# A change to a kernel

A Trainium2 kernel in Tile. Each change is traced through the code before it is run; then its result is given, and at the end why.

## The inputs

From the reference program:

~~~python
D_MODEL = 1024
BATCH = 1
SEQ = 256
DEPTH = 2
BRANCH_WIDTH = 512
N_BRANCHES = 3
SWA_Q_HEADS = 8
SWA_KV_HEADS = 2
SWA_GROUP = SWA_Q_HEADS // SWA_KV_HEADS
SWA_HEAD_DIM = BRANCH_WIDTH // SWA_Q_HEADS
WINDOW = 128
N_BUCKETS = 32
MAX_DISTANCE = 128
CONV_CHANNELS = BRANCH_WIDTH
CONV_WIDTH = 31
MLA_HEADS = 8
MLA_Q_RANK = 256
MLA_KV_RANK = 128
MLA_NOPE_DIM = 64
MLA_ROPE_DIM = 32
MLA_V_DIM = BRANCH_WIDTH // MLA_HEADS
ROPE_THETA = 10000.0
Q_BLOCK = 128
D_FF = 4 * D_MODEL
EPS = 1e-6
NEG_INF = -1e30
IN_SPLIT_SIZES = (
    SWA_Q_HEADS * SWA_HEAD_DIM,
    SWA_KV_HEADS * SWA_HEAD_DIM,
    SWA_KV_HEADS * SWA_HEAD_DIM,
    2 * CONV_CHANNELS,
    MLA_Q_RANK,
    MLA_KV_RANK,
    MLA_ROPE_DIM,
    N_BRANCHES * D_MODEL,
)
IN_COLS = sum(IN_SPLIT_SIZES)
IN_SPLIT_POINTS = tuple(sum(IN_SPLIT_SIZES[: i + 1]) for i in range(len(IN_SPLIT_SIZES) - 1))
GRID_W = 64
CTX_LEN = 256
RET_HEADS = 4
RET_DK = 128
RET_DV = 128
RET_CHUNK = 128
NA_HEADS = 8
def setup_inputs(seed=0):
    out = dict(first_inputs(seed))
    for name, value in second_inputs(seed + 1).items():
        if name != "x":
            out[name + "_2"] = value
    return out
def setup_inputs(seed=0):
    import zlib
    import numpy as np
    out = dict(_drawn_inputs(seed))
    spreads = {}
    factors = {'swa_sinks': 7.705,
     'g_q_norm': 8.0,
     'g_kv_norm': 4.817,
     'b_dw': 2.871,
     'b_conv_ln': 5.753,
     'ctx_2': 3.421,
     'b_mod_2': 5.042,
     'ab_log_decay_2': 28.64,
     'ab_rpb_2': 64.0,
     'pool_scale_2': 5.812,
     'moe_b_r1_2': 40.706,
     'moe_b_r2_2': 46.406}
    for name, (base, spread) in spreads.items():
        noise = np.random.default_rng([zlib.crc32(name.encode()), seed]).standard_normal(out[name].shape)
        drawn = base * np.exp(spread * noise) if base else spread * noise
        out[name] = jnp.asarray(drawn.astype(out[name].dtype))
    for name, factor in factors.items():
        out[name] = (out[name] * factor).astype(out[name].dtype)
    return out
~~~

## The kernel

This version passes the check below. Parts that the changes do not touch are left out, as marked.

~~~python
import math
from contextlib import ExitStack
import numpy as np
import concourse.bass as bass
import concourse.tile as tile
from concourse import mybir
F32 = mybir.dt.float32
F32R = mybir.dt.float32r
BF16 = mybir.dt.bfloat16
U32 = mybir.dt.uint32
I32 = mybir.dt.int32
AF = mybir.ActivationFunctionType
# ... lines 13 to 43 left out
def consts_k():
    return [("ident", np.eye(128)), ("ones", np.ones((128, 128)))]
# ... lines 46 to 52 left out
def pack(items):
    off, parts, o = {}, [], 0
    for n, a in items:
# ... lines 56 to 58 left out
        parts.append(a.astype(np.float32) if a.dtype != np.float32 else a)
# ... lines 60 to 97 left out
def consts_m():
# ... lines 99 to 103 left out
    ws = np.clip(q - 8, 0, 48)[:, None]
    ok = (k[None, :] >= ws) & (k[None, :] < ws + 16)
# ... lines 106 to 113 left out
def pool_bands():
    s = np.arange(256)[:, None]
    bands = []
    for w in (2, 4, 8, 16):
        lo, hi, r = pool_counts(w)
        m = np.where((s >= lo) & (s < hi), r, 0.0) - (s == np.arange(256))
        bands.append(np.stack([m[:128, :136], m[128:, 120:]]))
# ... lines 121 to 141 left out
                                                     np.asarray(i["moe_b_r2_2"])[l].reshape(-1)])) for l in range(2)], 1)),
    ]
PB_W = [("modsel", 8), ("cvec", 16), ("bmod", 96), ("lng", 32), ("lnb", 32), ("ldec", 8), ("psc", 8), ("br", 80)]
def host_b(i):
    out = {}
    out["wmod"] = np.ascontiguousarray(i["w_mod_2"])
    out["pB"] = pack(params_b(i))[1]
    out["cB"] = pack(consts_b())[1]
    out["cM"] = pack(consts_m())[1]
    out["ctxT"] = np.ascontiguousarray(np.asarray(i["ctx_2"])[0].T.reshape(8, 128, 256).transpose(1, 0, 2))
    out["wab"] = chunks(np.asarray(i["ab_w_in_2"])[0])
    out["wabo"] = chunks(np.asarray(i["ab_w_out_2"])[0])
    rpb = np.asarray(i["ab_rpb_2"])[0]
    w1 = np.asarray(i["moe_w_r1_2"])
    w2 = np.asarray(i["moe_w_r2_2"]).transpose(0, 2, 1, 3).reshape(2, D, 32)
    w = np.concatenate([w1, np.zeros_like(w1), w2], -1)
    out["wr"] = np.ascontiguousarray(w.reshape(2, 8, 128, 40).transpose(2, 0, 1, 3)).reshape(128, -1)
    out["lnout"] = np.stack([np.asarray(i["ln_g_2"])[1, 1], np.asarray(i["ln_b_2"])[1, 1]])
    out["cC"] = pack(consts_c())[1]
    out["cP"] = pack(pool_bands())[1]
    pw = np.asarray(i["pool_w_2"])[0]
    out["poolw"] = np.ascontiguousarray(pw.reshape(4, 2, 128, 256).transpose(2, 0, 1, 3)).reshape(128, 2048)
    out["wg"] = np.ascontiguousarray(i["moe_w_gate_2"])
    out["wu"] = np.ascontiguousarray(i["moe_w_up_2"])
    out["wdn2"] = np.ascontiguousarray(i["moe_w_down_2"])
    rpb = np.pad(rpb, ((0, 0), (0, 0), (48, 48)))
    rpb = np.stack([rpb[:, 7 - r:11 - r] for r in range(4)])
    out["rpb"] = np.ascontiguousarray(np.broadcast_to(rpb[:, :, :, None, :], (4, 8, 4, 64, 127)))
    return out
def params_a(i):
    return [
        ("gmix", cols128(i["g_mix"])),
        ("gmlp", cols128(i["g_mlp"])),
        ("gfin", cols128(i["g_final"])),
        ("sink", bcast(i["swa_sinks"])),
        ("gq", cols128(i["g_q_norm"])),
        ("gkv", cols128(i["g_kv_norm"])),
        ("taps", np.moveaxis(np.asarray(i["w_dw"]).reshape(2, 31, 4, 128), (3, 0, 2, 1), (0, 1, 2, 3))),
        ("bdw", cols128(i["b_dw"])),
        ("gcl", cols128(i["g_conv_ln"])),
        ("bcl", cols128(i["b_conv_ln"])),
    ]
PA_W = [("gmix", 16), ("gmlp", 16), ("gfin", 8), ("sink", 16), ("gq", 4), ("gkv", 2), ("taps", 248),
        ("bdw", 8), ("gcl", 8), ("bcl", 8)]
def host_a(i):
    w_in = np.asarray(i["w_in"])
    qs, ks, vs, us = w_in[:, :, :512], w_in[:, :, 512:640], w_in[:, :, 640:768], w_in[:, :, 768:1792]
    cq, ckv, kpe, gts = w_in[:, :, 1792:2048], w_in[:, :, 2048:2176], w_in[:, :, 2176:2208], w_in[:, :, 2208:]
    L = 2
    qp = qs.reshape(L, D, 2, 4, 64).transpose(0, 1, 3, 2, 4).reshape(L, D, 512)
    kpes = np.concatenate([kpe[..., 16:], kpe[..., :16]], -1)
    g1 = np.concatenate([ks, vs, ckv, kpe, kpe, kpes, kpes], -1)
    full = np.concatenate([us, g1, qp, gts], -1)
    out = {}
    out["win"] = np.stack([chunks(full[l]) for l in range(L)])
    out["wcq"] = np.ascontiguousarray(cq.reshape(L, 8, 128, 256).transpose(0, 2, 1, 3)).reshape(L, 128, 2048)
    wq = np.asarray(i["w_q_up"]).reshape(L, 2, 128, 8, 96)
    pe = wq[..., 64:]
    wq = np.concatenate([wq[..., :64], pe, pe[..., 16:], pe[..., :16]], -1)
    out["wqu"] = np.ascontiguousarray(wq.transpose(0, 2, 1, 3, 4)).reshape(L, 128, 2048)
    wkv = np.asarray(i["w_kv_up"]).reshape(L, 128, 8, 128)
    out["wkv"] = np.ascontiguousarray(np.concatenate(
        [wkv[..., :64].reshape(L, 128, 512), wkv[..., 64:].reshape(L, 128, 512)], -1))
    wb = np.asarray(i["w_branch"])
    wb0 = wb[:, 0].reshape(L, 2, 4, 64, D).transpose(0, 2, 1, 3, 4).reshape(L, 1, 512, D)
    wb = np.concatenate([wb0, wb[:, 1:]], 1)
    out["wbr"] = np.stack([np.concatenate([chunks(wb[l, n])[:, 0] for n in range(3)], 0) for l in range(L)])
    out["wout"] = np.stack([chunks(np.asarray(i["w_out"])[l]) for l in range(L)])
    wup = np.asarray(i["w_up"]).reshape(L, D, 8, 128, 4).transpose(0, 1, 2, 4, 3).reshape(L, D, 4096)
    out["wup"] = np.stack([chunks(wup[l]) for l in range(L)])
    out["wdn"] = np.ascontiguousarray(i["w_down"])
    out["xT"] = np.ascontiguousarray(np.asarray(i["x"])[0].T.reshape(8, 128, 256).transpose(1, 0, 2))
    out["pos"] = np.ascontiguousarray(np.asarray(i["positions"]).reshape(1, 256))
    out["pA"] = pack(params_a(i))[1]
    out["cA"] = pack(consts_a())[1]
    rel = np.asarray(i["rel_bias"])
    bcol = (np.arange(128) % 32)[:, None]
    gsel = np.arange(128)[:, None] // 32 == np.arange(4)[None, :]
    out["relc"] = pack([("rel", np.concatenate([rel] * 4, 0)), ("bcol", bcol), ("gsel", gsel)])[1]
    out["relc"] = np.ascontiguousarray(np.pad(out["relc"], ((0, 0), (0, 1))))
# ... lines 222 to 227 stand in the diff
    def __init__(self, tc, ctx, t, dbg=None):
        self.tc, self.nc, self.t, self.ctx = tc, tc.nc, t, ctx
        self.dbg = dbg or {}
    def dump(self, name, ap):
        if name in self.dbg:
            self.nc.sync.dma_start(self.dbg[name], ap)
    def pool(self, st, name, bufs=1, **kw):
        return st.enter_context(self.tc.tile_pool(name=name, bufs=bufs, reuse_waits="tile", **kw))
    def const(self, pool, items, name, key, eng=None):
        off, a = pack(items)
        c = pool.tile([128, a.shape[1]], F32, name=name)
        (eng or self.nc.scalar).dma_start(c, self.t[key])
        return lambda n: c[:, off[n][0]:off[n][0] + off[n][1]]
    def split(self, raw):
        nc = self.nc
        hi = self.whp.tile([128, 2048], F32R, name="wh")
        nc.scalar.copy(hi, raw)
        lo = self.wlp.tile([128, 2048], F32R, name="wl")
        nc.vector.tensor_sub(lo, raw, hi.bitcast(F32))
        return hi, lo
    def load_w(self, src, split=True):
        raw = self.wp.tile([128, 2048], F32, name="w")
        self.nc.sync.dma_start(raw, src)
        return self.split(raw) if split else raw
    def mm3(self, ps, wh, wl, xh, xl, start, stop):
        nc = self.nc
        nc.tensor.matmul(ps, wh, xh, start=start, stop=False, skip_group_check=True)
        nc.tensor.matmul(ps, wh, xl, start=False, stop=False, skip_group_check=True)
        nc.tensor.matmul(ps, wl, xh, start=False, stop=stop, skip_group_check=True)
    def mmt(self):
        return self.pmm.tile([128, 2, 256], F32, name="mm")
    def smt(self):
        return self.psm.tile([128, 512], F32, name="sm")
    @staticmethod
    def through(gen):
        while True:
            try:
                next(gen)
            except StopIteration as e:
                return e.value
    def proj(self, *a, **kw):
        return self.through(self.gproj(*a, **kw))
    def rows_proj(self, *a, **kw):
        return self.through(self.grows(*a, **kw))
    def gproj(self, srcs, x, blocks=4, width=512, kh=4, banks=None, k0=0, last=True):
        banks = banks or [self.mmt() for _ in range(blocks // 2)]
        for s, src in enumerate(srcs):
            wh, wl = self.load_w(src)
            wh = wh.rearrange("p (k c) -> p k c", c=width)
            wl = wl.rearrange("p (k c) -> p k c", c=width)
            for b in range(blocks):
                for k in range(kh):
                    kk = s * kh + k
                    cs = slice(b * 128, b * 128 + 128)
                    self.mm3(banks[b // 2][:, b % 2, :], wh[:, k, cs], wl[:, k, cs], x(0, kk), x(1, kk),
                             start=(k0 + kk == 0 and b % 2 == 0), stop=(last and kk == len(srcs) * kh - 1))
            yield
        return banks
    def grows(self, srcs, x):
        nc = self.nc
        banks = [self.mmt().rearrange("p a b -> p (a b)") for _ in range(2)]
        for s, src in enumerate(srcs):
            wh, wl = self.load_w(src)
            wh = wh.rearrange("p (k c) -> p k c", c=512)
            wl = wl.rearrange("p (k c) -> p k c", c=512)
            for b in range(2):
                tk = slice(b * 128, b * 128 + 128)
                for k in range(4):
                    kk = s * 4 + k
                    for n, (a, w) in enumerate(((0, wh), (0, wl), (1, wh))):
                        nc.tensor.matmul(banks[b], x(a, kk)[:, tk], w[:, k, :], start=(kk == 0 and n == 0),
                                         stop=(kk == 7 and n == 2), skip_group_check=True)
            yield
        return banks
    @staticmethod
    def b2(r, n=2):
        return r[:, None, :].to_broadcast([128, n, 256])
    def split_to(self, src, scale=None, hi=None, lo=None):
        nc = self.nc
        if scale is None:
# ... lines 308 to 312 left out
    def rsqrt(self, y, v, w, iters=3):
        nc = self.nc
        a = self.sp.tile([128, w], F32, name=f"rsq{w}")
        nc.vector.tensor_single_scalar(a.bitcast(I32), v.bitcast(I32), 1, op=ALU.logical_shift_right)
        nc.vector.tensor_scalar(y.bitcast(I32), a.bitcast(I32), -1, 0x5F3759DF, op0=ALU.mult, op1=ALU.add)
        for _ in range(iters):
# ... lines 319 to 322 left out
    def s256(self, name, bufs=1):
        return self.sp.tile([128, 256], F32, name=name, bufs=bufs)
    def setup(self):
# ... lines 326 to 334 left out
        self.ident, self.ones = ck("ident"), ck("ones")
    def open_ab(self):
# ... lines 337 to 341 left out
        self.sp = self.pool(st, "sp", 1)
# ... lines 343 to 357 left out
    def rope_tables(self):
# ... lines 359 to 362 left out
        pi = self.ring("ropep", (128, 256), I32)
        nc.scalar.dma_start(pi, self.t["pos"].broadcast_to([128, 256]))
        ws = self.ring("ropew", (128, 3, 256))
        pf, a, k = ws[:, 0, :], ws[:, 1, :], ws[:, 2, :]
# ... lines 367 to 384 left out
    def t5_bias(self):
# ... lines 386 to 388 left out
        pq = tp.tile([128, 2], I32, name="pq")
        nc.gpsimd.dma_start(pq, t["pos"].rearrange("o (b q) -> q (o b)", b=2), allow_slow_non_contiguous=True)
        pk = tp.tile([128, 256], I32, name="pk")
# ... lines 392 to 414 left out
        for i in range(3):
# ... lines 416 to 422 left out
            parts.append(bd.rearrange("p g h -> p (g h)"))
# ... lines 424 to 459 left out
        ps = self.smt()
# ... lines 461 to 471 left out
    def layer_a(self, l):
# ... lines 473 to 484 left out
        for banks, dst in zip(bu, (ua, ug)):
            for b, ps in enumerate(banks):
# ... lines 487 to 495 left out
        ps = self.smt()
        vr = self.sp.tile([128, 2, 128], F32, name="vr")
        for b in range(2):
            nc.tensor.transpose(ps[:, b * 128:(b + 1) * 128], vT[:, b * 128:(b + 1) * 128], self.ident)
# ... lines 500 to 508 left out
        ps = self.proj([t["wcq"][l]], xg, blocks=2, width=256, kh=8)[0]
# ... lines 510 to 512 left out
        for b, ps in enumerate(banks):
# ... lines 514 to 519 left out
        def gate(i):
            banks = self.proj([win[l, 4 + i, h] for h in range(2)], xg)
            g = self.a4("gate", *(("z", 2) if i < 2 else ("gate", 3)))
            for b, ps in enumerate(banks):
# ... lines 524 to 539 left out
        def branch(n):
            y = ys[n]
            for c in range(2):
                banks = self.proj([t["wbr"][l, 2 * n + c]], lambda part, k: y[part][:, k, :])
                g = gates[2 * n + c]
                for b, ps in enumerate(banks):
# ... lines 546 to 557 left out
        for _ in mods:
# ... lines 559 to 563 left out
        for c in range(2):
            banks = self.proj([t["wout"][l, c, h] for h in range(2)], lambda part, k: (zh, zl)[part][:, k, :])
            for b, ps in enumerate(banks):
# ... lines 567 to 583 left out
    def attend(self, qk, nkeys, scale, bias, sink, pv):
        nc = self.nc
        per = 512 // nkeys
        sm8 = lambda n: self.sp.tile([128, 8], F32, name=n, bufs=2)
        mx, nm, den, rd, es = sm8("mx"), sm8("nm"), sm8("den"), sm8("rd"), sm8("es")
        for g in range(2):
# ... lines 590 to 614 left out
            for kt in range(nkeys // 128):
                ps = self.smt()
                for i in range(4):
                    nc.tensor.transpose(ps[:, i * 128:(i + 1) * 128], pt[:, i, kt * 128:(kt + 1) * 128], self.ident)
                sb = self.ptp.tile([128, 4, 128], F32, name="PT")
                nc.scalar.copy(sb.rearrange("p a b -> p (a b)"), ps)
                sbs.append(sb)
# ... lines 622 to 624 left out
    def swa(self, l, qT, kT, vr):
# ... lines 626 to 628 left out
        for blk in range(2):
# ... lines 630 to 635 left out
            def pv(g, sbs):
                for kt, sb in enumerate(sbs):
# ... lines 638 to 654 left out
        ps = self.smt()
# ... lines 656 to 692 left out
    def mla(self, l):
# ... lines 694 to 696 left out
        for blk in range(2):
# ... lines 698 to 702 left out
            def pv(g, sbs):
                for i in range(4):
                    h = 4 * g + i
                    for kt, sb in enumerate(sbs):
# ... lines 707 to 730 left out
        ps = self.smt()
# ... lines 732 to 738 left out
        ps = self.smt()
# ... lines 740 to 754 left out
    def mlp(self, l):
        nc, t = self.nc, self.t
        xg = self.rms_in("gmlp", l)
        acc = [self.smt() for _ in range(3)] + [self.pmd.tile([128, 512], F32, name="md")]
        def up(g):
            banks = self.proj([t["wup"][l, g, h] for h in range(2)], xg)
            hh, hl = self.ytile("hh"), self.ytile("hl")
            for b, ps in enumerate(banks):
# ... lines 763 to 780 left out
        ps = self.mmt()
# ... lines 782 to 799 left out
    def mod_setup(self):
        nc = self.nc
        cv = self.PB("cvec")
        sg = self.sp.tile([128, 16], F32, name="csg")
# ... lines 804 to 810 left out
    def mods(self, i):
        nc = self.nc
        w = self.t["wmod"][i].rearrange("(p k) c -> p k c", k=8)
        for g in range(3):
            ps = self.pmod.tile([128, 512], F32, name="mod")
            for k in range(8):
                wt = self.load_w(w[:, k, g * 2048:(g + 1) * 2048], split=False)
                for n in range(4):
                    nc.tensor.matmul(ps[n * 32:(n + 1) * 32, :], self.sc32[:, k, :], wt[:, n * 512:(n + 1) * 512],
# ... lines 820 to 845 left out
    def decay_tables(self):
        nc = self.nc
        lg = self.lg = self.pb.tile([128, 8], F32, name="lg")
        s8 = lambda n: self.sp.tile([128, 8], F32, name=n)
# ... lines 850 to 892 left out
    def ctx_part(self):
# ... lines 894 to 901 left out
        for b, ps in enumerate(self.rows_proj(src(0), x)):
            nc.vector.tensor_copy(kc[:, b, :], ps)
        for b, ps in enumerate(self.rows_proj(src(1), x)):
            nc.vector.tensor_copy(vc[:, b, :], ps)
        wd = self.sp.tile([128, 2, 2, 4], F32, name="cdec")
# ... lines 907 to 924 left out
        for b, ps in enumerate(self.proj(src(2), x)):
            nc.vector.tensor_copy(self.nkc[:, 2 * b:2 * b + 2, :], ps)
        self.nvc = self.pbn.tile([128, 2, 512], F32, name="nvc")
        for b, ps in enumerate(self.rows_proj(src(3), x)):
            nc.vector.tensor_copy(self.nvc[:, b, :], ps)
    def rope_x(self, banks, dst, tab):
        nc = self.nc
        c, s = self.CB(tab + "c"), self.CB(tab + "s")
        for b, ps in enumerate(banks):
# ... lines 934 to 939 left out
    def mixer(self):
# ... lines 941 to 949 left out
        for b, ps in enumerate(self.proj(src(6), x)):
            nc.vector.tensor_copy(nqT[:, 2 * b:2 * b + 2, :], ps)
        nkT = self.n4("nkT")
        for b, ps in enumerate(self.proj(src(2), x)):
            nc.vector.tensor_copy(nkT[:, 2 * b:2 * b + 2, :], ps)
        nv = self.n4("nv", (128, 2, 512))
        for b, ps in enumerate(self.rows_proj(src(3), x)):
# ... lines 957 to 960 left out
        def g_ret():
            rq, rk = self.n4("rq"), self.n4("rk")
            rv, rg = self.n4("rv", (128, 2, 512)), self.n4("rg", (128, 2, 512))
            self.rope_x((yield from self.gproj(src(4), x)), rq, "q")
            self.rope_x((yield from self.gproj(src(0), x)), rk, "k")
            for b, ps in enumerate((yield from self.grows(src(1), x))):
                nc.vector.tensor_copy(rv[:, b, :], ps)
            for b, ps in enumerate((yield from self.grows(src(5), x))):
# ... lines 969 to 971 left out
            args.extend((rq, rk, rv, rg))
# ... lines 973 to 989 left out
    def affines(self):
# ... lines 991 to 993 left out
        for i, j, m, o in ((0, 0, 0, 24), (0, 1, 1, 0), (1, 0, 1, 24)):
# ... lines 995 to 1001 left out
            t = (self.cp if j else self.sp).tile([128, 2, 8], F32, name=f"mod{i}{j}")
# ... lines 1003 to 1006 left out
    def route_prep(self, l):
        nc = self.nc
        ab, W = self.mod1[l, 0], self.wr[:, l]
        ps = self.smt()
# ... lines 1011 to 1015 left out
        ps = self.smt()
# ... lines 1017 to 1019 left out
        ps = self.smt()
        nc.tensor.transpose(ps[0:16, 0:128], ab.rearrange("p a k -> p (a k)"), self.ident)
# ... lines 1022 to 1027 left out
    def rows(self, halves=(0, 1)):
# ... lines 1029 to 1031 left out
        st = self.sp.tile([128, 2, 2, 6], F32, name="bnst")
        mv = self.sp.tile([128, 2, 2], F32, name="bnmv")
        for n, c in enumerate(halves):
            for b in range(2):
# ... lines 1036 to 1039 left out
                for k in range(4):
                    nc.tensor.transpose(ps[:, k * 128:(k + 1) * 128], self.xT[:, c * 4 + k, b * 128:(b + 1) * 128], self.ident)
# ... lines 1042 to 1045 left out
        v, r, nm = (self.sp.tile([128, 2], F32, name=x) for x in ("rowv", "rowr", "rown"))
# ... lines 1047 to 1050 left out
    def spread(self, ps, cols):
        for b in range(2):
            self.nc.tensor.matmul(ps[:, b * 128:(b + 1) * 128], cols[:, b:b + 1].to_broadcast([128, 128]), self.ident,
                                  start=True, stop=True)
        return self.b2(ps)
    def state(self, i, j, mu, r, ps, order=(0, 1, 2, 3)):
# ... lines 1057 to 1064 left out
    def final(self, out):
        nc = self.nc
        V = nc.vector
        banks, mu, r, _ = self.rows()
# ... lines 1069 to 1075 left out
    def na(self, nqT, nkT, nv):
# ... lines 1077 to 1079 left out
        s8 = lambda n: self.sp.tile([128, 8], F32, name=n, bufs=2)
        stat = [[s8(n) for n in ("den", "mx", "nm", "rd")] for _ in range(2)]
# ... lines 1082 to 1099 left out
        def back(u):
# ... lines 1101 to 1106 left out
            for kt in range(4):
                nc.tensor.transpose(pt[:, kt * 128:(kt + 1) * 128], P[:, kt * 128:(kt + 1) * 128], self.ident)
# ... lines 1109 to 1125 left out
    def retention(self, rq, rk, rv, rg):
# ... lines 1127 to 1141 left out
        def back(h):
            att, qd = parts.pop(h)
            for b in range(2):
                tk = slice(b * 128, (b + 1) * 128)
                out = ops[b][:, h * 128:(h + 1) * 128]
                for j in range(2):
                    nc.tensor.matmul(out, att[:, j, tk], rv[:, j, h * 128:(h + 1) * 128], start=(j == 0), stop=False,
# ... lines 1149 to 1158 left out
        mu, va, r = (self.sp.tile([128, 8], F32, name=n) for n in ("gmu", "gva", "gr"))
# ... lines 1160 to 1173 left out
        for b in range(2):
            ps = self.smt().rearrange("p (a b) -> p a b", a=4)
            for h in range(4):
                nc.tensor.transpose(ps[:, h, :], o[:, b, h * 128:(h + 1) * 128], self.ident)
# ... lines 1178 to 1180 left out
    def pool_prep(self):
# ... lines 1182 to 1191 left out
        self.pls2 = self.sp.tile([128, 8], F32, name="pls2")
        nc.vector.tensor_mul(self.pls2, self.PB("psc"), self.mc[1][:, 16:24])
    def pool_mixer(self):
# ... lines 1195 to 1204 left out
        def window(g):
# ... lines 1206 to 1211 left out
            zs[g] = self.hdp.tile([128, 2, 256], F32, name="plz", tag="hT" if g % 2 else "hd")
# ... lines 1213 to 1231 left out
    def moe(self, l, halves=(0, 1)):
# ... lines 1233 to 1236 left out
        sm = lambda name, n, dt=F32: self.sp.tile([128, 2, n], dt, name=name)
# ... lines 1238 to 1240 left out
        for n, c in enumerate(halves):
# ... lines 1242 to 1244 left out
        lT = self.sp.tile([40, 256], F32, name="lT")
# ... lines 1246 to 1248 left out
        for b in range(2):
            nc.tensor.transpose(psl[:, b * 40:b * 40 + 40], lT[:, b * 128:(b + 1) * 128], self.ident[0:40, 0:40])
# ... lines 1251 to 1254 left out
        for b in range(2):
            V.scalar_tensor_tensor(lgt[:, b], psl[:, b * 40:b * 40 + 40], r[:, b:b + 1], nr[:, b], op0=ALU.mult, op1=ALU.add)
        tr = self.trp.tile([128, 2, 1024], F32, name="tr")
        for c in halves:
            for b in range(2):
                nc.scalar.activation(tr[:, b].rearrange("p (k a) -> p k a", k=8)[:, :, c * 64:(c + 1) * 64],
                                     banks[b][c].rearrange("p (a k) -> p k a", k=8), AF.Identity, bias=nm[:, b:b + 1],
                                     scale=r[:, b:b + 1])
        def top(x, n, name):
            m8, i8, ix = sm(name + "m", 8), sm(name + "i", 8, U32), sm(name + "x", n)
            for b in range(2):
                V.max(m8[:, b], x[:, b])
                V.max_index(i8[:, b], m8[:, b], x[:, b])
            V.tensor_copy(ix, i8[:, :, 0:n])
            return m8, ix
        gm, gi = top(lgt[:, :, 0:8], 1, "g")
        off, le = sm("off", 4), sm("le", 32)
        for b in range(2):
            V.tensor_scalar(off[:, b], iota[:, 0:4], gi[:, b], -1.0e38, op0=ALU.not_equal, op1=ALU.mult)
        for b in range(2):
            V.tensor_tensor(le[:, b].rearrange("p (g e) -> p g e", g=4), lgt[:, b, 8:40].rearrange("p (g e) -> p g e", g=4),
                            off[:, b, :, None].to_broadcast([128, 4, 8]), op=ALU.add)
        em, ei = top(le, 2, "e")
        A, o2 = sm("selA", 32, BF16), sm("o2", 32)
        for b in range(2):
            V.tensor_scalar(o2[:, b], iota[:, 0:32], ei[:, b, 1:2], None, op0=ALU.is_equal)
        for b in range(2):
            V.scalar_tensor_tensor(A[:, b], iota[:, 0:32], ei[:, b, 0:1], o2[:, b], op0=ALU.is_equal, op1=ALU.add)
        ps = self.smt()
        nc.tensor.matmul(ps[:, 0:64], self.trib, A.rearrange("p b e -> p (b e)"), start=True, stop=False, skip_group_check=True)
        nc.tensor.matmul(ps[:, 32:64], self.oneb, A[:, 0], start=False, stop=True, skip_group_check=True)
        pos = sm("pos", 32)
        V.tensor_scalar(pos, A, -1.0, 1000.0, op0=ALU.add, op1=ALU.mult)
        V.tensor_add(pos, pos, ps[:, 0:64].rearrange("p (b e) -> p b e", b=2))
        dms = [None] * 16
        def dispatch(p):
            d = self.dmp.tile([128, 2, 2, 64], F32, name="Dm")
            V.tensor_tensor(d, CC("iota")[:, None, None, 0:64].to_broadcast([128, 2, 2, 64]),
                            pos[:, :, 2 * p:2 * p + 2, None].to_broadcast([128, 2, 2, 64]), op=ALU.is_equal)
            dms[p] = d.rearrange("p b e s -> p b (e s)")
        xsel, sct, wsl = [None] * 16, [None] * 16, [None] * 16
        def gather(p):
            dispatch(p)
            xsel[p] = self.xsp.tile([128, 8, 128], F32, name="xs")
        def gather_half(p, h):
            ps = self.pmod.tile([128, 4, 128], F32, name="mod") if h else self.mmt().rearrange("p a b -> p (a b)").rearrange(
                "p (k s) -> p k s", k=4)
            for k in range(4):
                kk = h * 4 + k
                for b in range(2):
                    nc.tensor.matmul(ps[:, k, :], tr[:, b, kk * 128:(kk + 1) * 128], dms[p][:, b], start=(b == 0),
                                     stop=(b == 1))
            ab = self.mod2[l]
            for k in range(4):
                kk = h * 4 + k
                if k % 2:
                    nc.scalar.activation(xsel[p][:, kk, :], ps[:, k, :], AF.Identity, bias=ab[:, 1, kk:kk + 1],
                                         scale=ab[:, 0, kk:kk + 1])
                else:
                    V.tensor_scalar(xsel[p][:, kk, :], ps[:, k, :], ab[:, 0, kk:kk + 1], ab[:, 1, kk:kk + 1], op0=ALU.mult,
                                    op1=ALU.add)
        def scatter(p):
            d = dms[p]
            ps = self.pmod.tile([128, 2, 256], F32, name="mod")
            for b in range(2):
                nc.tensor.transpose(ps[:, 0, b * 128:(b + 1) * 128], d[:, b], self.ident)
            for b in range(2):
                nc.tensor.matmul(ps[:, 1, 0:2], d[:, b], comb[:, b, 2 * p:2 * p + 2], start=(b == 0), stop=(b == 1),
                                 skip_group_check=True)
            s = self.scp.tile([128, 256], F32R, name="sct")
            w = self.scp.tile([128, 1], F32, name="wsl")
            V.tensor_copy(s, ps[:, 0, :])
            V.tensor_copy(w[0:64], ps[0:64, 1, 0:1])
            V.tensor_copy(w[64:128], ps[64:128, 1, 1:2])
            sct[p], wsl[p] = s, w
        wts = self.wts
        def gateup(p):
            x = xsel[p]
            outs = []
            for j in range(2):
# ... lines 1335 to 1344 stand in the diff
            nc.scalar.activation(th, g, AF.Tanh, scale=0.5)
            V.scalar_tensor_tensor(th, th, 1.0, g, op0=ALU.add, op1=ALU.mult)
            V.scalar_tensor_tensor(hd.rearrange("p (k a) -> p a k", k=4), th.rearrange("p (a k) -> p a k", k=4), 0.5,
                                   u.rearrange("p (a k) -> p a k", k=4), op0=ALU.mult, op1=ALU.mult)
            return hd
        gather(0)
        gather_half(0, 0)
        gather_half(0, 1)
        hd = gateup(0)
        ge, gs, w1, w2 = sm("ge", 4), sm("gs", 1), sm("w1", 1), sm("w2", 1)
        V.tensor_sub(ge, lgt[:, :, 0:4], bc(gm[:, :, 0:1], 4))
        nc.scalar.activation(ge, ge, AF.Exp)
        V.tensor_reduce(gs, ge, axis=AX.X, op=ALU.add)
        V.reciprocal(gs, gs)
        V.tensor_sub(w2, em[:, :, 1:2], em[:, :, 0:1])
        nc.scalar.activation(w2, w2, AF.Exp)
        V.tensor_scalar(w1, w2, 1.0, None, op0=ALU.add)
        V.reciprocal(w1, w1)
        V.tensor_mul(w1, w1, gs)
        V.tensor_mul(w2, w2, w1)
        comb = sm("comb", 32)
        for b in range(2):
            V.tensor_scalar(comb[:, b], iota[:, 0:32], ei[:, b, 0:1], w1[:, b], op0=ALU.is_equal, op1=ALU.mult)
        V.tensor_mul(o2, o2, bc(w2, 32))
        V.tensor_add(comb, comb, o2)
        scatter(0)
        self.state(l, 0, mu, r, self.pmod.tile([128, 2, 256], F32, name="mod"))
        ps = self.smt()
        nc.tensor.matmul(ps[:, 0:32], self.oneb, A[:, 0], start=True, stop=False)
        nc.tensor.matmul(ps[:, 0:32], self.oneb, A[:, 1], start=False, stop=True)
        ov = sm("ov", 32)
        V.scalar_tensor_tensor(ov, pos, 63.5, comb, op0=ALU.is_ge, op1=ALU.mult)
        cnt = self.sp.tile([128, 1], F32, name="cnt")
# ... lines 1378 to 1395 stand in the diff
                    for e in range(2):
                        o = k * 512 if p == 15 else (k % 2) * 1024 + half * 512
                        w = wts[l, p][2][e][half if p == 15 else k // 2]
                        nc.tensor.matmul(ps[e * 64:(e + 1) * 64, :], hT[:, k, e * 64:(e + 1) * 64], w[:, o:o + 512],
                                         start=(k == 0), stop=(k == 3), skip_group_check=True)
                yh = self.yp.tile([128, 512], F32R, name="yh")
                yl = self.yp.tile([128, 512], F32R, name="yl")
                self.split_to(ps, wsl[p], hi=yh, lo=yl)
                for d in range(4):
                    dd = half * 4 + d
                    cs = slice(d * 128, (d + 1) * 128)
                    o = acc[dd // 2][:, dd % 2, :]
# ... lines 1408 to 1455 stand in the diff
        self.CC = self.const(pc, consts_c(), "cc", "cC", self.nc.gpsimd)
        self.trib, self.oneb = (pc.tile([128, 128], BF16, name=n) for n in ("trib", "oneb"))
        self.nc.vector.tensor_copy(self.trib, self.CC("tri"))
        self.nc.vector.tensor_copy(self.oneb, self.ones)
        self.xsp = self.pool(st, "xsp", 2)
        self.trp = self.pool(st, "trp", 1)
        self.dmp = self.pool(st, "dmp", 3)
        self.scp = self.pool(st, "scp", 3)
        self.hdp = self.pool(st, "hdp", 1)
        self.yp = self.pool(st, "yp", 2)
# ... lines 1466 to 1471 stand in the diff
        m = self.mc[l]
        flat = lambda ps: ps.rearrange("p a b -> p (a b)")
        ps = flat(self.mmt())
        for b in range(2):
            nc.tensor.transpose(ps[0:32, b * 128:(b + 1) * 128], ov[:, b, :], self.ident)
        ovT = self.yp.tile([32, 256], F32, name="ovT", tag="yh")
        V.tensor_copy(ovT, ps[0:32, 0:256])
        nc.sync.dma_start(t["scr_ov"], ovT)
        nc.sync.dma_start(t["scr_cnt"], cnts[0:1])
        ab = self.mod2[l]
        tT = self.xsp.tile([128, 8, 256], F32, name="tT", tag="tT", bufs=1)
        for k in range(8):
            ps = self.mmt()
            for b in range(2):
                nc.tensor.transpose(ps[:, 0, b * 128:(b + 1) * 128], tr[:, b, k * 128:(k + 1) * 128], self.ident)
            V.tensor_scalar(tT[:, k, :], ps[:, 0, :], ab[:, 0, k:k + 1], ab[:, 1, k:k + 1], op0=ALU.mult, op1=ALU.add)
        with tc.For_i(0, 32, 1) as i:
            c = self.yp.tile([1, 1], I32, name="ovc", tag="yh")
            nc.sync.dma_start(c, t["scr_cnt"][:, bass.ds(i, 1)])
            rv = nc.values_load(c, min_val=0, max_val=256)
            with tc.If(rv > 64):
                row = self.yp.tile([128, 256], F32, name="ovr", tag="yh")
                nc.sync.dma_start(row, t["scr_ov"][bass.ds(i, 1), :].broadcast_to([128, 256]))
                hid = [self.yp.tile([128, 2, 256], F32, name="ohd", tag="yl") for _ in range(2)]
                for c in range(4):
                    pg = self.mmt()
                    for j, src in enumerate((t["wg"], t["wu"])):
                        v = src[l, bass.ds(i, 1), :, c * 128:(c + 1) * 128].rearrange("o (p k) c -> p (o k) c", k=8)
                        for kh in range(2):
                            w = self.hdp.tile([128, 4, 128], F32, name="ow", tag="hT")
                            nc.sync.dma_start(w, v[:, kh * 4:kh * 4 + 4, :])
                            for k in range(4):
                                nc.tensor.matmul(pg[:, j, :], w[:, k, :], tT[:, kh * 4 + k, :], start=(j + kh + k == 0),
                                                 stop=(kh == 1 and k == 3), skip_group_check=True)
                    h = hid[c // 2][:, c % 2, :]
                    th = self.hdp.tile([128, 256], F32, name="oth", tag="th")
                    nc.scalar.activation(th, pg[:, 0, :], AF.Tanh, scale=0.5)
                    V.scalar_tensor_tensor(th, th, 1.0, pg[:, 0, :], op0=ALU.add, op1=ALU.mult)
                    V.scalar_tensor_tensor(th, th, 0.5, pg[:, 1, :], op0=ALU.mult, op1=ALU.mult)
                    V.tensor_mul(h, th, row)
                for d in range(4):
                    ps = self.mmt()
                    for c in range(4):
                        wd = self.hdp.tile([128, 256], F32, name="owd", tag="hT")
                        nc.sync.dma_start(wd, t["wdn2"][l, bass.ds(i, 1), c * 128:(c + 1) * 128, d * 256:(d + 1) * 256].rearrange(
                            "o p c -> (o p) c"))
                        for k in range(2):
                            nc.tensor.matmul(ps[:, k, :], wd[:, k * 128:(k + 1) * 128], hid[c // 2][:, c % 2, :],
                                             start=(c == 0 and k == 0), stop=(c == 3), skip_group_check=True)
                    for k in range(2):
                        dd = d * 2 + k
                        V.scalar_tensor_tensor(self.xT[:, dd, :], ps[:, k, :], m[:, 40 + dd:41 + dd], self.xT[:, dd, :],
                                               op0=ALU.mult, op1=ALU.add)
    def params(self):
        nc, t = self.nc, self.t
        self.cp = self.pool(self.ctx, "const")
        po, pw = offsets(PA_W)
        pa = self.cp.tile([128, pw], F32, name="ppa")
        nc.scalar.dma_start(pa, t["pA"])
        bo, bw = offsets(PB_W)
        pb = self.cp.tile([128, bw], F32, name="ppb")
        nc.gpsimd.dma_start(pb, t["pB"])
        self.P = lambda n: pa[:, po[n][0]:po[n][0] + po[n][1]]
        self.PB = lambda n: pb[:, bo[n][0]:bo[n][0] + bo[n][1]]
        self.mc = [self.cp.tile([128, 48], F32, name="mc0"), self.cp.tile([128, 48], F32, name="mc1")]
        self.mctx = self.cp.tile([128, 16], F32, name="mctx")
        self.wr = self.cp.tile([128, 2, 8, 40], F32, name="wr")
        nc.gpsimd.dma_start(self.wr.rearrange("p l k c -> p (l k c)"), t["wr"])
    def run(self, out):
        nc = self.nc
        self.params()
        self.setup()
        self.open_ab()
        for l in range(2):
            self.layer_a(l)
        self.sa.close()
        self.open_b()
        self.decay_tables()
        self.affines()
        r = self.rms_stat(self.s256("mr"), self.mp)
        for k in range(8):
            nc.vector.scalar_tensor_tensor(self.xT[:, k, :], self.xT[:, k, :], self.P("gfin")[:, k:k + 1], r,
                                           op0=ALU.mult, op1=ALU.mult)
        self.dump("xf", self.xT)
        self.ctx_part()
# ... lines 1557 to 1563 stand in the diff
        self.pool_mixer()
        self.moe(1, (1, 0))
        self.final(out)
        self.sc.close()
        self.smw.close()
_SCRATCH = [("scr_bk", (49152,), BF16), ("scr_bias", (8, 49152), F32), ("scr_ov", (32, 256), F32), ("scr_mod", (2, 16, 128), F32),
            ("scr_cnt", (1, 32), I32)]
def build(tc, t, out):
    with ExitStack() as ctx:
        k = K(tc, ctx, t)
        k.run(out)
def kernel(**inputs):
    import concourse.bacc as bacc
    from concourse.bass_utils import run_bass_kernel_spmd
    arrays = host_a(inputs)
    arrays.update(host_b(inputs))
    nc = bacc.Bacc("TRN2", target_bir_lowering=False, num_devices=1)
    t = {n: nc.dram_tensor(n, a.shape, mybir.dt.from_np(a.dtype), kind="ExternalInput").ap() for n, a in arrays.items()}
    for n, shape, dt in _SCRATCH:
        t[n] = nc.dram_tensor(n, shape, dt, kind="Internal").ap()
    out = nc.dram_tensor("out", (256, 1024), F32, kind="ExternalOutput").ap()
    with tile.TileContext(nc) as tc:
        build(tc, t, out)
    r = run_bass_kernel_spmd(nc, [arrays], core_ids=[0]).results[0]["out"]
    return np.asarray(r).reshape(1, 256, 1024)
~~~

## The check

Each version is built for the chip and then run in the instruction-level simulator with its race detector on. The run must end, and the outputs must be finite and agree with the reference within bounds. A version can fail by a data race, a semaphore race, a deadlock, NaN or inf, wrong values, a read of memory that it has not written, or a refusal by the build. The simulator fills memory that was never written with NaN and refuses most reads of bytes that still belong to an earlier tile. Tile gives a tile its slot at its first write; tiles of one tag take their slots in the order in which the code first writes them, while other ready work may be reordered; a deadlock over slots is found when the kernel is built.

## Change 1, to the kernel above

~~~diff
--- before.py
+++ after.py
@@ -222,6 +222,7 @@
     out["cK"] = pack(consts_k())[1]
     out["cS"] = pack(swa_mask())[1]
     return out
+COND = True
 NMW = 16
 NAW = 8
 class K:
@@ -1335,10 +1336,12 @@
                 ps = flat(self.mmt())
                 for k in range(8):
                     for e in range(2):
-                        nc.tensor.matmul(ps[e * 64:(e + 1) * 64, :], x[:, k, e * 64:(e + 1) * 64],
+                        mm = nc.tensor.matmul(ps[e * 64:(e + 1) * 64, :], x[:, k, e * 64:(e + 1) * 64],
                                          wts[l, p][j][e][k // 4][:, (k % 4) * 512:(k % 4 + 1) * 512], start=(k == 0),
                                          stop=(k == 7), skip_group_check=True)
                 outs.append(ps)
+                self.load()
+            self.after = mm.ins
             g, u = outs
             th = self.hdp.tile([128, 512], F32, name="th")
             hd = self.hdp.tile([128, 512], F32, name="hd")
@@ -1378,18 +1381,19 @@
         V.tensor_reduce(cnt, ps[:, 0:32], axis=AX.X, op=ALU.max)
         cnti = self.sp.tile([128, 1], I32, name="cnti")
         V.tensor_copy(cnti, cnt)
-        cnts = self.sp.tile([128, 32], I32, name="cnts")
+        cnts = self.cnts = self.sp.tile([128, 32], I32, name="cnts")
         V.tensor_copy(cnts, ps[:, 0:32])
         acc = [self.smt() for _ in range(3)] + [self.pmd.tile([128, 512], F32, name="md")]
         acc = [a.rearrange("p (a b) -> p a b", a=2) for a in acc]
         def down(p, hd):
             ps = flat(self.mmt())
             for k in range(4):
-                nc.tensor.transpose(ps[:, k * 128:(k + 1) * 128], hd[:, k * 128:(k + 1) * 128], self.ident)
+                mm = nc.tensor.transpose(ps[:, k * 128:(k + 1) * 128], hd[:, k * 128:(k + 1) * 128], self.ident)
             hT = self.hdp.tile([128, 4, 128], F32, name="hT")
             nc.scalar.copy(hT.rearrange("p a b -> p (a b)"), ps)
             if p < 15:
-                gather_half(p + 1, 1)
+                with tc.issue_after(mm.ins):
+                    gather_half(p + 1, 1)
             for half in range(2):
                 ps = flat(self.mmt())
                 for k in range(4):
@@ -1408,48 +1412,58 @@
                     nc.tensor.matmul(o, yh[:, cs], sct[p], start=(p == 0 and dd % 2 == 0), stop=False, skip_group_check=True)
                     nc.tensor.matmul(o, yl[:, cs], sct[p], start=False, stop=(p == 15), skip_group_check=True)
         for p in range(16):
-            if p < 15:
-                self.loads(l, p + 1)
-            elif l == 0:
-                self.loads(1, 0)
             if p:
                 hd = gateup(p)
-                scatter(p)
-            if p < 15:
-                gather(p + 1)
-                gather_half(p + 1, 0)
+            with tc.issue_after(self.after):
+                if p:
+                    scatter(p)
+                if p < 15:
+                    gather(p + 1)
+                    gather_half(p + 1, 0)
             down(p, hd)
+            if p != 5:
+                self.load()
             if p == 2 and l == 0:
                 self.pool_prep()
             if p == 5:
                 rv = nc.values_load(cnti[0:1, 0:1], min_val=0, max_val=256)
                 with tc.If(rv > 64):
                     self.overflow(l, ov, cnts, tr)
+                self.load()
             if p == 14 and l == 1:
                 self.gb = self.trp.tile([128, 2, 1024], F32, name="gb", tag="tr")
                 nc.scalar.dma_start(self.gb, t["lnout"][None].broadcast_to([128, 2, 1024]))
         for k in range(8):
             V.scalar_tensor_tensor(self.xT[:, k, :], acc[k // 2][:, k % 2, :], m[:, 40 + k:41 + k], self.xT[:, k, :],
                                    op0=ALU.mult, op1=ALU.add)
-    def loads(self, l, p):
-        t = self.t
-        ws = []
-        for n, k in (("wg", 8), ("wu", 8), ("wdn2", 4)):
+    def load(self, n=1):
+        t, nc = self.t, self.nc
+        for _ in range(n):
+            g = self.nload
+            if g == 96:
+                return
+            self.nload += 1
+            l, p, j = g // 48, g // 3 % 16, g % 3
+            name, k = (("wg", 8), ("wu", 8), ("wdn2", 4))[j]
+            if p > 1 and j == 0:
+                self.rv = [nc.values_load(self.cnts[0:1, 2 * p + e:2 * p + e + 1], engines=[mybir.EngineType.SP], min_val=0,
+                                          max_val=256) for e in range(2)]
             w = [[None, None], [None, None]]
-            cols = k == 4 and p == 15
-            for e, h in ((0, 0), (1, 0), (0, 1), (1, 1)) if cols else ((0, 0), (0, 1), (1, 0), (1, 1)):
-                v = t[n][l, 2 * p + e].rearrange("(p k) c -> p k c", k=k)
-                i = self.nmw % NMW
-                self.nmw += 1
-                wt = w[e][h] = (self.mwp if i < 12 else self.mwq).tile([128, 2048], F32, name="mw", tag=f"mw{i}")
+            cols = j == 2 and p == 15
+            for i, (e, h) in enumerate(((0, 0), (1, 0), (0, 1), (1, 1)) if cols else ((0, 0), (0, 1), (1, 0), (1, 1))):
+                i += g % 4 * 4
+                v = t[name][l, 2 * p + e].rearrange("(p k) c -> p k c", k=k)
+                if len(self.mws) == i:
+                    self.mws.append((self.mwp if i < 12 else self.mwq).tile([128, 2048], F32, name="mw", tag=f"mw{i}"))
+                wt = w[e][h] = self.mws[i]
                 v = v[:, :, h * 512:(h + 1) * 512] if cols else v[:, h * k // 2:(h + 1) * k // 2, :]
-                self.nc.sync.dma_start(wt.rearrange("p (k c) -> p k c", k=4 if cols else k // 2), v)
-            ws.append(w)
-        self.wts[l, p] = ws
+                nc.sync.dma_start(wt.rearrange("p (k c) -> p k c", k=4 if cols else k // 2), v,
+                                  **(dict(cond=self.rv[e] > 0) if COND and p > 1 else {}))
+            self.wts.setdefault((l, p), []).append(w)
     def open_mw(self):
         st = self.smw = ExitStack()
         self.mwp = self.pool(st, "mwp", 1, side="right")
-        self.wts, self.nmw = {}, 0
+        self.wts, self.mws, self.nload = {}, [], 0
     def open_c(self):
         st = self.sc = ExitStack()
         pc = self.pc = self.pool(st, "pc")
@@ -1466,6 +1480,7 @@
         self.sp = self.pool(st, "sp3", 1)
         if NMW > 12:
             self.mwq = self.pool(self.smw, "mwq", 1, side="right")
+            self.load()
     def overflow(self, l, ov, cnts, tr):
         nc, t, tc = self.nc, self.t, self.tc
         V = nc.vector
@@ -1557,7 +1572,7 @@
         self.mixer()
         self.sbx.close()
         self.open_mw()
-        self.loads(0, 0)
+        self.load(3)
         self.sab.close()
         self.open_c()
         self.moe(0)
~~~

### Trace

1. Hunks in order.
- `COND = True`: new constant.
- `gateup`: keeps the last matmul as `mm`, calls `self.load()` after each j, sets `self.after`.
- `self.cnts` names the `cnts` tile, [128, 32] I32, pool `sp3`.
- `down`: `gather_half(p + 1, 1)` goes under `tc.issue_after(mm.ins)`.
- p loop: `loads` removed; `scatter`, `gather`, `gather_half(.., 0)` go under `issue_after(self.after)`; one `self.load()` after `down`, or after the `If` when p is 5.
- `load` replaces `loads`: group counter g from 0 to 95, 16 lasting tiles `self.mws` with tags `mw0` to `mw15`, a `values_load` of `self.cnts` on SP, and `cond=` on the DMAs for p > 1.
- `open_mw`: new counters. `open_c`: one `self.load()`. `run`: `self.load(3)`.

2. Group to slot. g = 48l + 3p + j, and the slots are `i += g % 4 * 4`. g=0 takes 0 to 3, g=1 takes 4 to 7, g=2 takes 8 to 11, all in `mwp`. g=3 takes 12 to 15 in `mwq`, and that call stands directly after `mwq` is opened. `len(self.mws) == i` holds in rising order 0 to 15, so each tile is created once. Group g overwrites group g-4. SBUF use equals that of the old tags.

3. Call schedule in `moe(0)`. `nload` is 4 on entry. `gateup(0)` loads g=4 after j=0 and g=5 after j=1. g=4 is (p1, wu) over g=0 (p0, wg), whose readers were just traced. g=5 is (p1, wdn2) over g=1 (p0, wu), likewise just traced. After `down(0)`, g=6 (p2, wg) goes over g=2 (p0, wdn2). In general `gateup(p)` loads 3p+4 and 3p+5, and the call after `down(p)` loads 3p+6; each replaces 3p, 3p+1, 3p+2, read just before in code order. Is a group ever used before it is loaded? `gateup(p)` needs 3p, loaded after `down(p-2)`, and 3p+1, loaded in `gateup(p-1)`. `down(p)` needs 3p+2, also from `gateup(p-1)`. At p=5 the load of g=21 follows the `If` and serves p=7. The order holds, and Tile tracks write-after-read on the same tile.

4. Layer boundary. After `down(14)` of l=0 comes g=48 (l1, p0, wg). `gateup(15)` loads 49 and 50, and the call after `down(15)` loads 51 (l1, p1, wg). `moe(1)` enters with `nload` 52, which is 48+4, the same pattern. In layer 1 g=95 is loaded in `gateup(14)` as 48+3·14+5; later calls return at 96. All 96 groups are issued.

5. Who writes `self.cnts` before its first read? The first group with p > 1 and j == 0 is g=6, after `down(0)`, which follows `V.tensor_copy(cnts, ps[:, 0:32])`. In layer 1, g=52 and 53 are issued in `gateup(0)` with p=1 and need no count; g=48 to 51 have p ≤ 1 too. g=54 comes after `self.cnts` is rebound to the layer 1 tile. The last layer 0 read is g=45, after `down(13)`. Index `2 * p + e` reaches 31, inside 32 columns. The groups j=1 and j=2 of one p reuse `self.rv` before the next j=0 replaces it: g=3p+6 sets it, 3p+7 and 3p+8 follow. No stale count is used.

6. Meaning of the count. `ps[:, 0:32]` is `oneb` times `A[:, 0]` plus `A[:, 1]`, so the column is the number of tokens routed to each expert, 0 to 256, within `max_val`. `cond` skips the load for an expert with no token.

7. What a skipped DMA leaves. Can the matmul then read unwritten bytes? All 16 tiles are fully written by g=0 to 3, which are unconditional, each [128, 2048]. The tile object stays the same afterwards, so a skipped load leaves older finite weights under the same tile name. No read of foreign bytes arises, unlike the old per-load tiles would give.

8. Does the expert index match the slot? With order (0,0),(0,1),(1,0),(1,1) or the `cols` order, `w[e][h]` and `self.rv[e]` use the same e in the same loop trip. The data layout of each DMA is unchanged from `loads`.

9. Values for an empty expert. `pos` is `(A - 1) * 1000` plus the prefix count, which is 0 there, so `pos` is -1000 and `d` is zero in those 64 columns. `xsel` there is the bias `ab[:, 1]`, finite. Gate, up and down run with stale weights of another matrix, all finite fp32 weights of moderate size; `Tanh` is bounded and the products stay finite. `wsl` is `d` times `comb`, zero on those partitions, and `sct` rows are zero, so the contribution to `acc` is exactly zero. The body of `split_to` is left out, but both factors are zero. The `overflow` path loads its own weights from DRAM and is untouched.

10. The added order edges. `issue_after` adds an edge from later-traced instructions on the TensorE to an earlier-traced one. `self.after` at p=0 is the last matmul of `gateup(0)`, traced before the loop; at p ≥ 1 it is that of `gateup(p)`. All edges point backward in code order, so they form no cycle. At p=6 the target is traced after the `If` of p=5, in the same block as its users. At p=15 of `down` no block is opened. Slot use of `mmt`, `pmod`, `dmp` (3), `xsp` (2) keeps the old code order. PSUM flags are unchanged.

11. SP queue neighbours. SP now issues: register load of `cnts`, then conditional DMAs, each waiting for TensorE readers of the old group. Could SP block work those readers need? The readers of g-4 depend on earlier loads only, already issued. The `overflow` block uses `nc.sync` DMAs, and the g=21 load is placed after it, so nothing before the `If` is added for p=7's first group. The `rv` for p=6 is loaded at g=18 after `down(4)` and used by g=19 and 20 in `gateup(5)`, all before the `If`. No `self.rv` value lives across the conditional block; the one for p=7 is made after it.

12. Registers and the skipped completion. Each `moe` makes 28 register loads on SP only. All depend on `cnts` alone, so the scheduler could move them early and keep many live; the lines that allocate registers are not printed. Whether a DMA skipped by `cond` still raises its semaphore by 16 is not shown either; the Trainium skill does not say. Its page "DMA: Bandwidth & Descriptors" states only that the full 16 means the data landed. The kernel writes no waits of its own here, Tile places them all, so the printed lines give no mismatch.

13. Removed waits. The old fresh tile per load waited for the release of the earlier tile of the tag. The new code replaces this with the write-after-read dependence on the same tile against the matmuls of `gateup` and `down`. Pools `mwp` and `mwq` close at `self.smw.close()`, after the last reader.

14. Weighing. The ring arithmetic, the layer boundary, the count source and the zero contribution all close. The riskiest new access is the matmul read of `self.mws[i]` after a skipped DMA; it is closed by `COND and p > 1`, which leaves the first fill of all 16 tiles unconditional, and by `wt = w[e][h] = self.mws[i]`, which keeps the tile identity. The remaining risk is a build refusal over SP registers or the `cond` form, which the printed lines do not show. The forecast is a pass.

Verdict before the run: it passes the check (chance of passing: 66 in 100).

### Result

The version passed the check.

## Why change 1 passed

A near version read memory that it had not written, or went out of bounds:

~~~text
RuntimeError: Attempt to read data for sbuf tensor mw_12197 (id: 1105) accessed memory that's potentially conflicting with
  - mw_11857 (line 1447, 
~~~

From that version to this one (the hunks that bear on the fault; 7 others are left out):

~~~diff
--- before.py
+++ after.py
@@ -1432,26 +1437,32 @@
             V.scalar_tensor_tensor(self.xT[:, k, :], acc[k // 2][:, k % 2, :], m[:, 40 + k:41 + k], self.xT[:, k, :],
                                    op0=ALU.mult, op1=ALU.add)
-    def loads(self, l, p):
-        t = self.t
-        ws = []
-        for n, k in (("wg", 8), ("wu", 8), ("wdn2", 4)):
+    def load(self, n=1):
+        t, nc = self.t, self.nc
+        for _ in range(n):
+            g = self.nload
+            if g == 96:
+                return
+            self.nload += 1
+            l, p, j = g // 48, g // 3 % 16, g % 3
+            name, k = (("wg", 8), ("wu", 8), ("wdn2", 4))[j]
+            if p > 1 and j == 0:
+                self.rv = [nc.values_load(self.cnts[0:1, 2 * p + e:2 * p + e + 1], engines=[mybir.EngineType.SP], min_val=0,
+                                          max_val=256) for e in range(2)]
             w = [[None, None], [None, None]]
-            cols = k == 4 and p == 15
-            if n == "wg" and p > 1:
-                rv = [self.nc.values_load(self.cnts[0:1, 2 * p + e:2 * p + e + 1], engines=[mybir.EngineType.SP], min_val=0,
-                                          max_val=256) for e in range(2)]
-            for e, h in ((0, 0), (1, 0), (0, 1), (1, 1)) if cols else ((0, 0), (0, 1), (1, 0), (1, 1)):
-                v = t[n][l, 2 * p + e].rearrange("(p k) c -> p k c", k=k)
-                i = self.nmw % NMW
-                self.nmw += 1
-                wt = w[e][h] = (self.mwp if i < 12 else self.mwq).tile([128, 2048], F32, name="mw", tag=f"mw{i}")
+            cols = j == 2 and p == 15
+            for i, (e, h) in enumerate(((0, 0), (1, 0), (0, 1), (1, 1)) if cols else ((0, 0), (0, 1), (1, 0), (1, 1))):
+                i += g % 4 * 4
+                v = t[name][l, 2 * p + e].rearrange("(p k) c -> p k c", k=k)
+                if len(self.mws) == i:
+                    self.mws.append((self.mwp if i < 12 else self.mwq).tile([128, 2048], F32, name="mw", tag=f"mw{i}"))
+                wt = w[e][h] = self.mws[i]
                 v = v[:, :, h * 512:(h + 1) * 512] if cols else v[:, h * k // 2:(h + 1) * k // 2, :]
-                self.nc.sync.dma_start(wt.rearrange("p (k c) -> p k c", k=4 if cols else k // 2), v, **(dict(cond=rv[e] > 0) if p > 1 else {}))
-            ws.append(w)
-        self.wts[l, p] = ws
+                nc.sync.dma_start(wt.rearrange("p (k c) -> p k c", k=4 if cols else k // 2), v,
+                                  **(dict(cond=self.rv[e] > 0) if COND and p > 1 else {}))
+            self.wts.setdefault((l, p), []).append(w)
     def open_mw(self):
         st = self.smw = ExitStack()
         self.mwp = self.pool(st, "mwp", 1, side="right")
-        self.wts, self.nmw = {}, 0
+        self.wts, self.mws, self.nload = {}, [], 0
     def open_c(self):
         st = self.sc = ExitStack()
~~~

The weak place is the matmul in `gateup` or `down` that reads `wts[l, p]` after a DMA skipped by `cond=self.rv[e] > 0`. The deciding rule comes from the check and the message: the simulator refuses most reads of bytes that still belong to an earlier tile, and the message shows it refusing a read of an `mw` tile.

The near version already had `cond=rv[e] > 0`, but made a fresh tile for each load: `wt = w[e][h] = (...).tile([128, 2048], F32, name="mw", tag=f"mw{i}")`. With the DMA skipped, that tile was never written and its slot still held the tag's earlier tile. The message names two such tiles, `mw_12197` against `mw_11857`; its line 1447 is that `tile` line in the near version, and `cond=rv[e] > 0` skips a load only when the count read for the expert is zero. The original kernel had the same fresh tiles but no `cond`, so each was filled.

This version creates 16 tiles once, under `if len(self.mws) == i`, and reuses them through `wt = w[e][h] = self.mws[i]`. Groups 0 to 3 have p ≤ 1, so `COND and p > 1` leaves the first fill unconditional. Group g overwrites g-4 only after its readers are traced. An empty expert has `pos` at -1000, so its rows of `sct` and `wsl` are zero and the stale finite weights add nothing.

A chip run of either version is not run.

The trace in hindsight. Step 7 decided it: a skipped load leaves finite weights under the same tile, and its remark on per-load tiles matches the near version's message. Steps 3 and 4 recount correctly (3p+4, 3p+5, 3p+6; 52 on entry to `moe(1)`; 95 in `gateup(14)`), as do the 28 added SP loads of step 12.

Step 9 rested partly on the left-out body of `split_to`, and step 12 on unprinted behaviour. The result settles, for the build and the simulator only, that the registers fit, that the `cond` form is accepted, and that a skipped DMA leaves no wait unmet.

To carry over. When a DMA gains `cond=`, check that its destination tile was already fully written under the same tile object before any reader, since a fresh tile per load is left unwritten when the DMA is skipped. Then check that the stale contents are finite and are multiplied by zero.
